# A change to a kernel

A Trainium2 kernel in raw Bass. Each change is traced through the code before it is run; then its result is given, and at the end why.

## The inputs

From the reference program:

~~~python
D_MODEL = 1024
BATCH = 1
SEQ = 256
DEPTH = 2
GRID_W = 64
CTX_LEN = 256
N_MOD = 9
D_FF = 2816
RMS_EPS = 1e-6
NEG_INF = -1e30
ROPE_THETA = 10000.0
N_MIX_GROUPS = 4
GROUP_W = D_MODEL // N_MIX_GROUPS
MIX_W = N_MIX_GROUPS * GROUP_W
MLA_HEADS = 4
MLA_NOPE = 64
MLA_ROPE = 32
MLA_V = GROUP_W // MLA_HEADS
MLA_Q_LORA = 256
MLA_KV_LORA = 128
MLA_QBLK = 128
NAT_HEADS = 4
NAT_HD = GROUP_W // NAT_HEADS
NAT_KR = 8
NAT_KC = 16
GDN_HEADS = 4
GDN_DK = 64
GDN_DV = GROUP_W // GDN_HEADS
GDN_CHUNK = 64
SSM_HEADS = 4
SSM_P = GROUP_W // SSM_HEADS
SSM_GROUPS = 2
SSM_STATE = 128
SSM_CHUNK = 128
CONV_K = 5
MLA_COLS = MLA_Q_LORA + MLA_KV_LORA + MLA_ROPE
NAT_COLS = 3 * GROUP_W
GDN_QK = GDN_HEADS * GDN_DK
GDN_QKV = 2 * GDN_QK + GDN_HEADS * GDN_DV
GDN_COLS = GDN_QKV + GROUP_W + 4 * GDN_HEADS
SSM_XBC = GROUP_W + 2 * SSM_GROUPS * SSM_STATE
SSM_COLS = GROUP_W + SSM_XBC + 2 * SSM_HEADS
IN_COLS = MLA_COLS + NAT_COLS + GDN_COLS + SSM_COLS
~~~

The reference program's inputs, by name, type and shape:

~~~text
x: float32 [1, 256, 1024]
c: float32 [1, 1024]
ctx: float32 [1, 256, 1024]
c_ctx: float32 [1024]
w_mod: float32 [2, 1024, 9216]
b_mod: float32 [2, 9216]
norm_g: float32 [2, 6, 1024]
ffn1_w1: float32 [2, 1024, 2816]
ffn1_w3: float32 [2, 1024, 2816]
ffn1_w2: float32 [2, 2816, 1024]
ffn2_w1: float32 [2, 1024, 2816]
ffn2_w3: float32 [2, 1024, 2816]
ffn2_w2: float32 [2, 2816, 1024]
w_in: float32 [2, 1024, 3256]
w_out: float32 [2, 1024, 1024]
mla_gq: float32 [2, 256]
mla_gkv: float32 [2, 128]
mla_wuq: float32 [2, 256, 384]
mla_wukv: float32 [2, 128, 512]
mla_gout: float32 [2, 256]
nat_rpb: float32 [2, 4, 15, 31]
nat_gout: float32 [2, 256]
gdn_conv_w: float32 [2, 5, 768]
gdn_a_log: float32 [2, 2, 4]
gdn_dt_bias: float32 [2, 2, 4]
gdn_gnorm: float32 [2, 64]
ssm_conv_w: float32 [2, 5, 768]
ssm_conv_b: float32 [2, 768]
ssm_a_log: float32 [2, 2, 4]
ssm_dt_bias: float32 [2, 2, 4]
ssm_d: float32 [2, 4]
ssm_gnorm: float32 [2, 256]
~~~

## The kernel

This version passes the check below. Parts that the changes do not touch are left out, as marked.

~~~python
from contextlib import ExitStack
import numpy as np
# ... lines 3 to 14 stand in the diff
C_IDENT, C_ONES, C_TRI, C_NEG, C_HALF, C_NATM = 0, 128, 256, 512, 768, 896
C_COS, C_SIN, C_ROT, C_SEL, C_LEV = 960, 1216, 1472, 1504, 1506
# ... lines 17 to 29 left out
    first = np.clip(q - window // 2, 0, grid_w - window)
# ... lines 31 to 53 left out
def trunk(nc, out, consts, x, c, ctx, c_ctx, w_mod, b_mod, norm_g, ffn1_w1, ffn1_w3, ffn1_w2,
# ... lines 55 to 57 left out
    LAYERS, D, _ = w_in.shape
    KC = D // P
    FF = ffn1_w1.shape[2]
    FB = FF // P
    LAT, CTX = x.shape[1], ctx.shape[1]
    T = LAT + CTX
    HALF = CTX
    assert LAT == CTX == 256 and D == 1024 and FF == 2816
    NMOD = w_mod.shape[2] // D
    NH = 4
# ... lines 68 to 96 stand in the diff
        gpre = sb("gpre", [P, 3, KC, 2])
        gpost = sb("gpost", [P, 3, KC, 2])
        scT = sb("scT", [P, KC, 2])
        epsc = sb("epsc", [P, 2])
# ... lines 101 to 103 left out
        small = sb("small", [P, 64])
        mlaw = sb("mlaw", [P, 2 * 384 + 512])
        ps = [es.enter_context(nc.psum_tensor(f"bank{b}", [P, 512], F32)) for b in range(8)]
        sems = {}
        def sem(name):
            if name not in sems:
                sems[name] = es.enter_context(nc.semaphore(name))
            return sems[name]
        ident = cst[:, C_IDENT:C_IDENT + P]
# ... lines 113 to 118 left out
        def view(at, *shape, parts=slice(0, P)):
            n = int(np.prod(shape))
            v = arena[parts, at:at + n]
            if len(shape) == 1:
                return v
# ... lines 124 to 135 stand in the diff
        dtr = view(8256, NT, 8)
        cT = view(8288, 3, T)
        krT = view(9824, T)
        nqkT = view(10336, 4, T)
        natv = view(12384, NT, 256)
        cin = view(13408, 12, 2, 260)
        ATT = 13408
# ... lines 143 to 150 left out
        natb = view(ATT + 9216, 2, NH, 256)
# ... lines 152 to 181 left out
        uTf = uT[:, :, :].rearrange("p k t -> p (k t)")
        PARAM_DMAS = 7 + LAYERS * 17
        def rows(w):
            return w.rearrange("(k p) n -> p k n", p=P)
        weights_landed = [sem(f"weights_landed{s}") for s in range(RING)]
# ... lines 187 to 198 stand in the diff
                count[0] += 1
                eng.drain().then_inc(met, 1)
                eng.wait_ge(met, 4 * count[0])
            return meet
        def linked(eng, s):
            count = [0]
            def link(ins):
                count[0] += 1
                ins.then_inc(s, 1)
# ... lines 208 to 213 stand in the diff
        x_ready, x_squared, x_scaled = sem("x_ready"), sem("x_squared"), sem("x_scaled")
# ... lines 215 to 243 stand in the diff
        def tile_of(d, n):
            return n if d == 0 else B_TILE[n]
        def att_units(l):
            tiles = range(NT) if l < LAYERS - 1 else (2, 3)
# ... lines 248 to 255 stand in the diff
            return [2 * h + i for h in hs for i in range(2)]
        SUBS = ((0, False), (1, True), (2, True))
        block = es.enter_context(nc.Block())
        @block.sync
# ... lines 260 to 299 stand in the diff
                sp.dma_start(xin[:, t, :], src).then_inc(params_in, 16)
            sp.dma_start(crow[0:8, :], c_ctx.rearrange("(k p) -> k p", p=P)).then_inc(params_in, 16)
            sp.dma_start(crow[8:16, :], c[0].rearrange("(k p) -> k p", p=P)).then_inc(params_in, 16)
            dmas = 7
            for l in range(LAYERS):
# ... lines 305 to 317 left out
                for at, gp, sp_ in ((0, gdn_dt_bias, ssm_dt_bias), (16, gdn_a_log, ssm_a_log)):
                    for kind, par in enumerate((gp, sp_)):
                        dst = gpar[:, l, at:at + 16].rearrange("p (d k h) -> p d k h", d=2, k=2)[:, :, kind, :]
                        rows_of.append((dst, par[l].partition_broadcast(P)))
                rows_of.append((gpar[:, l, 32:36], ssm_d[l].partition_broadcast(P)))
                for dst, src in rows_of:
                    sp.dma_start(dst, src).then_inc(params_in, 16)
                dmas += len(rows_of)
# ... lines 326 to 355 stand in the diff
        @block.tensor
        def _(pe):
            meet = meeting(pe)
            def landed(n, turn=0):
                pe.wait_ge(weights_landed[n % RING], 32 * (n // RING + 1) + 32 * turn)
            def setup():
# ... lines 362 to 367 left out
                pe.transpose(ps[1][:, 0:16], crow[0:16, :], ident[0:16, 0:16]).then_inc(setup_t, 1)
                for m in range(KC):
                    if m >= 6:
                        pe.wait_ge(setup_copied, m - 5)
                    for t in range(NT):
                        last = pe.transpose(ps[(2 + m) % 8][:, t * P:(t + 1) * P],
# ... lines 374 to 390 stand in the diff
                        last = pe.matmul(ps[6][:, t:t + 1], src(m)[:, t * P:(t + 1) * P], ones[:, 0:1],
# ... lines 392 to 394 left out
                for t in tiles:
                    last = pe.matmul(ps[5][:, t * P:(t + 1) * P], rst[:, t:t + 1].to_broadcast([P, P]),
                                     ident, start=True, stop=True)
                last.then_inc(rms_spread, 1)
            def prenorm(l, j, hs):
                pe.wait_ge(x_squared, 8 * (3 * l + j + 1))
                norm(6 * l + 2 * j, lambda m: sq[:, m, :], KC, tiles_of(hs))
# ... lines 402 to 440 stand in the diff
                        landed(n0 + j)
                        piece = j
                    pw = IN_PIECES[j][1]
                    wv = ring[:, (n0 + j) % RING, 0:KC * pw].rearrange("p (k n) -> p k n", k=KC)
# ... lines 445 to 457 left out
                    if n + 1 == NU or UNITS[n + 1][1] != j:
                        pe.drain().then_inc(pieces_done, 1)
# ... lines 460 to 699 left out
            def scan_out(l):
                pe.wait_ge(sem("scan_normed"), l + 1)
                for b, src in enumerate((o_tm, o_tm, y_tm, y_tm)):
                    for t in tiles_of(halves(l, True)):
                        last = pe.transpose(ps[b][:, t * P:(t + 1) * P],
                                            src[:, t, (b % 2) * P:(b % 2 + 1) * P], ident)
# ... lines 706 to 721 stand in the diff
            def store():
# ... lines 723 to 757 left out
        def _(act):
# ... lines 759 to 761 left out
            def setup():
# ... lines 763 to 768 left out
                A(scT[:, :, :].rearrange("p k v -> p v k"), ps[1][:, 0:16].rearrange("p (v k) -> p v k", v=2),
                  ACT.Silu).then_inc(setup_copied, 1)
                for m in range(KC):
                    act.wait_ge(setup_t, 3 + m)
# ... lines 773 to 780 stand in the diff
                A(std[:, a:b], ps[6][:, a:b], ACT.Sqrt, bias=epsc[:, 0:1], scale=1.0 / D).then_inc(rms_ready, 1)
            def prenorm(l, j, hs):
                t0 = HALF * hs[0]
                p = 3 * l + j
                for m in range(KC):
                    if p:
# ... lines 787 to 818 stand in the diff
                    bank = ps[n % 4]
                    scale = 1.0
                    if to == "cin":
                        dst, src = cin[:, b, :, 2:258], bank[:, :].rearrange("p (s n) -> p s n", s=2)
                    elif to == "krT":
                        dst, src = krT[64:96, :], bank[64:96, :]
# ... lines 825 to 830 left out
                    A(dst, src, ACT.Copy, scale=scale).then_inc(proj_copied, 1)
# ... lines 832 to 893 left out
            def invert(l):
                for t in range(NT):
# ... lines 896 to 901 left out
                    for s in range(1, N_LEVELS):
                        c0 = w0 * N_LEVELS + 2 * s
                        for d in range(2):
                            act.wait_ge(sem("p1_ready"), c0 + d + 1)
                            A(P1[:, d, :], ps[2 + d][:, :], ACT.Copy).then_inc(sem("p1_copied"), 1)
            def scan(l):
# ... lines 908 to 918 left out
                t0 = HALF * halves(l, True)[0]
                for b in range(4):
# ... lines 921 to 931 stand in the diff
                    A(view(i * 512, 512), ps[i][:, :], ACT.Copy).then_inc(sem("out_copied"), 1)
            setup()
# ... lines 934 to 939 stand in the diff
                prenorm(l, 1, both)
# ... lines 941 to 947 left out
                invert(l)
# ... lines 949 to 956 stand in the diff
            store()
        @block.vector
        def _(dve):
# ... lines 960 to 963 left out
            def wide(a, n):
                return a.unsqueeze(len(a.shape)).to_broadcast([*a.shape, n])
            def heads(a):
                return a.rearrange("p (h n) -> p h n", h=NH)
# ... lines 968 to 979 stand in the diff
                    def part(i):
                        return modT[:, (3 * j + i) * KC:(3 * j + i + 1) * KC, :]
                    g = [wide(prm[:, l, 72 + (2 * j + i) * KC:72 + (2 * j + i + 1) * KC], 2) for i in range(2)]
                    STT(gpre[:, j], part(1), 1.0, g[0], ALU.add, ALU.mult)
                    last = STT(gpost[:, j], part(2), 1.0 if j == 1 else 0.5, g[1], ALU.mult, ALU.mult)
                link(last)
                V.memset(small[:, 58:59], 0.0).then_inc(mod_ready, 1)
            def norm(n, tiles):
                dve.wait_ge(rms_ready, n + 1)
                a, b = tiles[0], tiles[-1] + 1
                V.reciprocal(rst[:, a:b], std[:, a:b]).then_inc(rstd_ready, 1)
                dve.wait_ge(rms_spread, n + 1)
            def prenorm(l, j, hs):
# ... lines 993 to 1008 stand in the diff
                TT(yacc[:, at[1]:T], yacc[:, at[1]:T], ysq[:, at[1]:T], ALU.add).then_inc(y_summed, 1)
            def postnorm(l, j, hs, y):
                t0 = HALF * hs[0]
                q = 3 * l + j
                norm(6 * l + 2 * j + 1, tiles_of(hs))
                for m in range(KC + 1):
                    if m < KC:
                        TT(y(m), y(m), ps[5][:, t0:T], ALU.mult).then_inc(y_scaled, 1)
                    if m:
                        dve.wait_ge(y_scaled, 8 * q + m)
                        for h in hs:
                            o = slice(h * HALF, (h + 1) * HALF)
                            a = h * HALF - t0
                            last = STT(xT[:, m - 1, o], y(m - 1)[:, a:a + HALF], gpost[:, j, m - 1, h:h + 1],
                                       xT[:, m - 1, o], ALU.mult, ALU.add)
# ... lines 1024 to 1044 stand in the diff
                for b in range(12):
                    dve.wait_ge(proj_copied, NU * l + CIN_UNIT[b] + 1)
                    dst = convT[:, b, :].rearrange("p (s n) -> p s n", s=2)
# ... lines 1048 to 1055 left out
            def mla_prep(l):
                dve.wait_ge(sem("c_std"), l + 1)
                V.reciprocal(rst[:, 0:8], std[:, 0:8]).then_inc(sem("c_rstd"), 1)
# ... lines 1059 to 1293 left out
            def add_out(n, ts, out_tm, from_state, within, tmp, egc, done):
# ... lines 1295 to 1307 left out
                last.then_inc(done, 1)
            def out_proj(l, hs):
                t0 = HALF * hs[0]
# ... lines 1311 to 1317 stand in the diff
            neg_a()
# ... lines 1319 to 1324 stand in the diff
                conv(l)
# ... lines 1326 to 1332 left out
                meet()
# ... lines 1334 to 1339 stand in the diff
        def _(pool):
# ... lines 1341 to 1347 left out
            for l in range(LAYERS):
                pool.wait_ge(u_dve, 8 * (3 * l + 2))
                G.memset(cin[:, :, :, 0:2], 0.0)
                G.memset(cin[:, :, :, 258:260], 0.0).then_inc(pads_zero, 1)
# ... lines 1352 to 1414 left out
~~~

## The check

Each version is built for the chip and then run in the instruction-level simulator with its race detector on. The run must end, and the outputs must be finite and agree with the reference within bounds. A version can fail by a data race, a semaphore race, a deadlock, NaN or inf, wrong values, a read of memory that it has not written, or a refusal by the build. The simulator fills memory that was never written with NaN and refuses most reads of bytes that still belong to an earlier tile.

## Change 1, to the kernel above

~~~diff
--- before.py
+++ after.py
@@ -3,12 +3,13 @@
 import concourse.bass as bass
 from concourse import mybir
 F32 = mybir.dt.float32
+F32R = mybir.dt.float32r
 ALU = mybir.AluOpType
 ACT = mybir.ActivationFunctionType
 AX = mybir.AxisListType.X
 P = 128
-RING = 3
-SLOT = 8 * 528
+RING = 4
+SLOT = 8 * 272
 EPS = 1e-6
 NEG = -1e30
 N_LEVELS = 7
@@ -68,29 +69,36 @@
     ROWS, RW = 4, 64
     NT = T // P
     MLA_SCALE, NAT_SCALE, GDN_SCALE = 96 ** -0.5, 64 ** -0.5, 64 ** -0.5
-    MOD_PIECES = NMOD * D // 512
-    UP_PIECES = FF // 256
-    DOWN_PIECES = KC
-    IN_PIECES = [(1184, 512), (1696, 528), (2224, 512), (2736, 520), (0, 416), (416, 512), (928, 256)]
-    OUT_PIECES = 2
+    PARTS = 2
+    HB = FB // PARTS
+    MOD_PIECES = NMOD * D // 256
+    IN_PIECES = [(1184, 256), (1440, 256), (1696, 256), (1952, 272), (2224, 256), (2480, 256), (2736, 256),
+                 (2992, 264), (0, 256), (256, 160), (416, 256), (672, 256), (928, 256)]
+    OUT_PIECES = D // 256
+    FFN_PIECES = [(f"{way}{part}", count) for part in range(PARTS) for way, count in (("up", HB), ("down", KC))]
     stages = []
     for l in range(LAYERS):
-        stages += [("mod", l, MOD_PIECES), ("up0", l, UP_PIECES), ("down0", l, DOWN_PIECES),
-                   ("in", l, len(IN_PIECES)), ("out", l, OUT_PIECES),
-                   ("up1", l, UP_PIECES), ("down1", l, DOWN_PIECES)]
-    FIRST_PIECE, n = {}, 0
-    for name, l, count in stages:
-        FIRST_PIECE[name, l] = n
-        n += count
+        stages += [(("mod", l), MOD_PIECES, False)]
+        stages += [((f"{name}", l, 0), count, True) for name, count in FFN_PIECES]
+        stages += [(("in", l), len(IN_PIECES), False), (("out", l), OUT_PIECES, False)]
+        stages += [((f"{name}", l, 1), count, True) for name, count in FFN_PIECES]
+    FIRST_PIECE, SPLITS_BEFORE, n_split = {}, [], 0
+    for name, count, is_split in stages:
+        FIRST_PIECE[name] = len(SPLITS_BEFORE)
+        for _ in range(count):
+            SPLITS_BEFORE.append(n_split if is_split else None)
+            n_split += is_split
     es = ExitStack()
     with es:
+        ARENA = 29184
         def sb(name, shape):
             return es.enter_context(nc.sbuf_tensor(name, shape, F32))
+        arena_at = -(-nc.sbuf_base // 32) * 32
+        arena = sb("arena", [P, ARENA])
         cst = sb("cst", [P, C_END])
         xT = sb("xT", [P, KC, T])
         uT = sb("uT", [P, KC, T])
         ring = sb("ring", [P, RING, SLOT])
-        arena = sb("arena", [P, 25696])
         prm = sb("prm", [P, LAYERS, 196])
         gpar = sb("gpar", [P, LAYERS, 36])
         modT = sb("modT", [P, NMOD * KC, 2])
@@ -124,12 +132,16 @@
             names = "abcd"[:len(shape)]
             return v.rearrange(f"p ({' '.join(names)}) -> p {' '.join(names)}",
                                **{k: s for k, s in zip(names, shape)})
-        hT = view(0, FB, T)
-        sq = view(FB * T, KC, T)
-        FT = FB * T + KC * T
-        silu_t = view(FT, 2, T)
-        ysq = view(FT + 1024, T)
-        yacc = view(FT + 1536, T)
+        def rounded(name, at, *shape):
+            return nc.alloc_sbuf_tensor_at(name, [P, *shape], F32R, offset=arena_at + 4 * at)
+        uh, ul = rounded("uh", 0, KC, T), rounded("ul", 4096, KC, T)
+        wh, wl = rounded("wh", 8192, 2, 2048), rounded("wl", 12288, 2, 2048)
+        hh, hl = rounded("hh", 16384, HB, T), rounded("hl", 22016, HB, T)
+        sq = view(16384, KC, T)
+        silu_t = view(27648, 2, T)
+        ysq = silu_t[:, 0, :]
+        yacc = view(28672, T)
+        mod_rows = [view(27648 + 256 * b, 256, parts=slice(0, 2)) for b in range(2)]
         convT = view(0, 12, T)
         zgG = view(6144, NT, 272)
         zgS = view(7232, NT, 256)
@@ -187,12 +199,15 @@
         met = sem("met")
         def landed(eng, n0, j, turns=0):
             eng.wait_ge(weights_landed[(n0 + j) % RING], 32 * ((n0 + j) // RING + 1) + 32 * turns)
-        def over_pieces(eng, count, body):
-            with eng.Fori(0, count // RING) as turn:
+        def over_pieces(eng, count, body, peel=0, last=1):
+            turns = (count - last) // RING
+            for p in range(peel * RING):
+                body(p // RING, p % RING, p)
+            with eng.Fori(peel, turns) as turn:
                 for j in range(RING):
-                    body(turn, j)
-            for j in range(count % RING):
-                body(count // RING, j)
+                    body(turn, j, None)
+            for p in range(turns * RING, count):
+                body(turns, p - turns * RING, p)
         def meeting(eng):
             count = [0]
             def meet():
@@ -208,6 +223,10 @@
                 eng.wait_ge(s, count[0])
             return link
         pieces_done = sem("pieces_done")
+        wh_ready, wl_ready = sem("wh_ready"), sem("wl_ready")
+        uh_ready, ul_ready = sem("uh_ready"), sem("ul_ready")
+        hh_ready, hl_ready = sem("hh_ready"), sem("hl_ready")
+        row_copied, row_turned = sem("row_copied"), sem("row_turned")
         params_in, mla_w_in, nat_bias_in = sem("params_in"), sem("mla_w_in"), sem("nat_bias_in")
         setup_t, setup_copied = sem("setup_t"), sem("setup_copied")
         mod_ready = sem("mod_ready")
@@ -215,29 +234,24 @@
         u_dve, u_act = sem("u_dve"), sem("u_act")
         sums_ready, rms_ready, rstd_ready, rms_spread = (
             sem("sums_ready"), sem("rms_ready"), sem("rstd_ready"), sem("rms_spread"))
-        even_up, silu_done, gated = sem("even_up"), sem("silu_done"), sem("gated")
+        w1_done, silu_done, gated = sem("w1_done"), sem("silu_done"), sem("gated")
         y_mixed, y_copied, y_sq, y_summed, y_scaled = (
             sem("y_mixed"), sem("y_copied"), sem("y_sq"), sem("y_summed"), sem("y_scaled"))
         proj_ready, proj_copied, pads_zero, conv_done, conv_act = (
             sem("proj_ready"), sem("proj_copied"), sem("pads_zero"), sem("conv_done"), sem("conv_act"))
         UNITS = []
-        for b in range(4):
-            UNITS.append(("fm", 0, b * P, P, ("cin", b)))
-        for b in range(2):
-            UNITS.append(("fm", 1, b * P, P, ("cin", 4 + b)))
-        UNITS += [(t, 1, 256, 272, ("zgG", t)) for t in range(NT)]
-        UNITS += [(t, 2, 0, 256, ("zgS", t)) for t in range(NT)]
-        for b in range(2):
-            UNITS.append(("fm", 2, 256 + b * P, P, ("cin", 6 + b)))
-        for b in range(4):
-            UNITS.append(("fm", 3, b * P, P, ("cin", 8 + b)))
-        UNITS += [(t, 3, 512, 8, ("dtr", t)) for t in range(NT)]
-        for b in range(3):
-            UNITS.append(("fm", 4, b * P, P, ("cT", b)))
-        UNITS.append(("fm", 4, 384, 32, ("krT", 0)))
-        for b in range(4):
-            UNITS.append(("fm", 5, b * P, P, ("nqkT", b)))
-        UNITS += [(t, 6, 0, 256, ("natv", t)) for t in range(NT)]
+        for j in range(3):
+            UNITS += [("fm", j, b * P, P, ("cin", 2 * j + b)) for b in range(2)]
+        UNITS += [(t, 3, 0, 272, ("zgG", t)) for t in range(NT)]
+        UNITS += [(t, 4, 0, 256, ("zgS", t)) for t in range(NT)]
+        for j in range(3):
+            UNITS += [("fm", 5 + j, b * P, P, ("cin", 6 + 2 * j + b)) for b in range(2)]
+        UNITS += [(t, 7, 256, 8, ("dtr", t)) for t in range(NT)]
+        UNITS += [("fm", 8, b * P, P, ("cT", b)) for b in range(2)]
+        UNITS += [("fm", 9, 0, P, ("cT", 2)), ("fm", 9, P, 32, ("krT", 0))]
+        for j in range(2):
+            UNITS += [("fm", 10 + j, b * P, P, ("nqkT", 2 * j + b)) for b in range(2)]
+        UNITS += [(t, 12, 0, 256, ("natv", t)) for t in range(NT)]
         NU = len(UNITS)
         CIN_UNIT = {d[1]: n for n, (_, _, _, _, d) in enumerate(UNITS) if d[0] == "cin"}
         B_TILE = (1, 0, 3, 2)
@@ -248,8 +262,10 @@
             return [(mx, t, h) for mx in range(2) for t in tiles for h in range(NH)]
         ATT_BEFORE = [sum(len(att_units(i)) for i in range(l)) for l in range(LAYERS + 1)]
         NLV = N_LEVELS - 1
-        Y_BANKS = (4, 5, 7)
-        Y_CREDIT, GATE_CREDIT = 3, 2
+        Y_BANKS = (4, 7)
+        Y_CREDIT, GATE_CREDIT = 2, 2
+        def y_before(l, j):
+            return (2 * PARTS + 1) * KC * l + (0, PARTS * KC, (PARTS + 1) * KC)[j]
         def halves(l, after):
             return (0, 1) if l < LAYERS - 1 or not after else (1,)
         def tiles_of(hs):
@@ -260,40 +276,46 @@
         def _(sp):
             def piece(n, turn, srcs):
                 if n >= RING:
-                    sp.wait_ge(pieces_done, n - RING + 1 + RING * turn)
+                    before = SPLITS_BEFORE[n - RING]
+                    if before is None:
+                        sp.wait_ge(pieces_done, n - RING + 1 + RING * turn)
+                    else:
+                        sp.wait_ge(wl_ready, before + 1 + RING * turn)
                 for dst, src in srcs:
                     sp.dma_start(dst, src).then_inc(weights_landed[n % RING], 16)
             def cols(n, k, w):
                 return ring[:, n % RING, 0:k * w].rearrange("p (k w) -> p k w", k=k)
             def stage(n0, count, srcs):
+                for j in range(RING):
+                    piece(n0 + j, 0, srcs(j, n0 + j))
                 whole = count // RING
-                if n0 == 0:
-                    for j in range(RING):
-                        piece(j, 0, srcs(j, j))
+                if whole > 1:
                     with sp.Fori(0, whole - 1) as turn:
-                        for j in range(RING):
-                            piece(RING + j, turn, srcs(turn * RING + RING + j, j))
-                else:
-                    with sp.Fori(0, whole) as turn:
-                        for j in range(RING):
+                        for j in range(RING, 2 * RING):
                             piece(n0 + j, turn, srcs(turn * RING + j, n0 + j))
-                for j in range(count % RING):
-                    piece(n0 + whole * RING + j, 0, srcs(whole * RING + j, n0 + whole * RING + j))
+                for j in range(whole * RING, count):
+                    piece(n0 + j, 0, srcs(j, n0 + j))
             def mod_srcs(wm):
                 def srcs(p, n):
-                    dst = cols(n, KC, 512)
-                    return [(dst[:, h:h + 4, :], wm[:, h:h + 4, bass.ds(p * 512, 512)]) for h in (0, 4)]
+                    dst = cols(n, KC, 256)
+                    return [(dst[:, h:h + 4, :], wm[:, h:h + 4, bass.ds(p * 256, 256)]) for h in (0, 4)]
                 return srcs
-            def up_srcs(w1, w3):
+            def up_srcs(w1, w3, part):
                 def srcs(p, n):
-                    dst = ring[:, n % RING, 0:4096].rearrange("p (w k n) -> p w k n", w=2, k=KC)
-                    return [(dst[:, i], w[:, :, bass.ds(p * 256, 256)]) for i, w in enumerate((w1, w3))]
+                    dst = ring[:, n % RING, 0:2048].rearrange("p (w k n) -> p w k n", w=2, k=KC)
+                    return [(dst[:, i], w[:, :, bass.ds(p * P + part * HB * P, P)])
+                            for i, w in enumerate((w1, w3))]
                 return srcs
-            def down_srcs(w2):
+            def down_srcs(w2, part):
                 def srcs(p, n):
-                    dst = cols(n, FB, P)
-                    return [(dst[:, h:h + 11, :], w2[:, h:h + 11, bass.ds(p * P, P)]) for h in (0, 11)]
+                    dst = cols(n, HB, P)
+                    return [(dst[:, a:b, :], w2[:, part * HB + a:part * HB + b, bass.ds(p * P, P)])
+                            for a, b in ((0, 6), (6, HB))]
                 return srcs
+            def ffn(l, f, w1, w3, w2):
+                for part in range(PARTS):
+                    stage(FIRST_PIECE[f"up{part}", l, f], HB, up_srcs(rows(w1[l]), rows(w3[l]), part))
+                    stage(FIRST_PIECE[f"down{part}", l, f], KC, down_srcs(rows(w2[l]), part))
             sp.dma_start(cst[:, :], consts[:, :]).then_inc(params_in, 16)
             for t in range(NT):
                 src = (ctx if t < 2 else x)[0, (t % 2) * P:(t % 2 + 1) * P, :]
@@ -326,30 +348,30 @@
             assert dmas == PARAM_DMAS
             for l in range(LAYERS):
                 stage(FIRST_PIECE["mod", l], MOD_PIECES, mod_srcs(rows(w_mod[l])))
-                stage(FIRST_PIECE["up0", l], UP_PIECES, up_srcs(rows(ffn1_w1[l]), rows(ffn1_w3[l])))
-                stage(FIRST_PIECE["down0", l], DOWN_PIECES, down_srcs(rows(ffn1_w2[l])))
-                sp.dma_start(mlaw[:, 0:768].rearrange("p (k n) -> p k n", k=2), rows(mla_wuq[l])
-                             ).then_inc(mla_w_in, 16)
-                sp.dma_start(mlaw[:, 768:1280], mla_wukv[l]).then_inc(mla_w_in, 16)
-                with nc.allow_non_contiguous_dma(reason="Toeplitz expansion of the window bias"):
-                    for t in range(2):
-                        for rq in range(2):
-                            for h in range(NH):
-                                at = ((l * NH + h) * 15 + 7 - (2 * t + rq)) * 31 + 15 - (RW - 1)
-                                src = bass.AP(nat_rpb.tensor, at, [(1, RW), (31, ROWS), (1, RW)])
-                                dst = natb[rq * RW:(rq + 1) * RW, t, h, :].rearrange("p (r k) -> p r k", r=ROWS)
-                                sp.dma_start(dst, src).then_inc(nat_bias_in, 16)
+                ffn(l, 0, ffn1_w1, ffn1_w3, ffn1_w2)
                 wi, wo = rows(w_in[l]), rows(w_out[l])
                 for j, (c0, w) in enumerate(IN_PIECES):
                     n = FIRST_PIECE["in", l] + j
                     dst = cols(n, KC, w)
                     piece(n, 0, [(dst[:, h:h + 4, :], wi[:, h:h + 4, c0:c0 + w]) for h in (0, 4)])
+                    if j != RING:
+                        continue
+                    sp.dma_start(mlaw[:, 0:768].rearrange("p (k n) -> p k n", k=2), rows(mla_wuq[l])
+                                 ).then_inc(mla_w_in, 16)
+                    sp.dma_start(mlaw[:, 768:1280], mla_wukv[l]).then_inc(mla_w_in, 16)
+                    with nc.allow_non_contiguous_dma(reason="Toeplitz expansion of the window bias"):
+                        for t in range(2):
+                            for rq in range(2):
+                                for h in range(NH):
+                                    at = ((l * NH + h) * 15 + 7 - (2 * t + rq)) * 31 + 15 - (RW - 1)
+                                    src = bass.AP(nat_rpb.tensor, at, [(1, RW), (31, ROWS), (1, RW)])
+                                    dst = natb[rq * RW:(rq + 1) * RW, t, h, :].rearrange("p (r k) -> p r k", r=ROWS)
+                                    sp.dma_start(dst, src).then_inc(nat_bias_in, 16)
                 for j in range(OUT_PIECES):
                     n = FIRST_PIECE["out", l] + j
-                    dst = cols(n, KC, 512)
-                    piece(n, 0, [(dst[:, h:h + 4, :], wo[:, h:h + 4, j * 512:(j + 1) * 512]) for h in (0, 4)])
-                stage(FIRST_PIECE["up1", l], UP_PIECES, up_srcs(rows(ffn2_w1[l]), rows(ffn2_w3[l])))
-                stage(FIRST_PIECE["down1", l], DOWN_PIECES, down_srcs(rows(ffn2_w2[l])))
+                    dst = cols(n, KC, 256)
+                    piece(n, 0, [(dst[:, h:h + 4, :], wo[:, h:h + 4, j * 256:(j + 1) * 256]) for h in (0, 4)])
+                ffn(l, 1, ffn2_w1, ffn2_w3, ffn2_w2)
             sp.wait_ge(sem("out_copied"), 4)
             sp.dma_start(out.rearrange("b (t p) n -> p (b t) n", p=P), view(0, 2, D)).then_inc(sem("stored"), 16)
             sp.wait_ge(sem("stored"), 16)
@@ -374,17 +396,26 @@
                                             xin[:, t, m * P:(m + 1) * P], ident)
                     last.then_inc(setup_t, 1)
             def mod(l):
-                n0 = FIRST_PIECE["mod", l]
-                def body(turn, j):
+                n0, m0 = FIRST_PIECE["mod", l], MOD_PIECES * l
+                def turn_row(turn, j, before):
+                    pe.wait_ge(row_copied, m0 + j + 1 + RING * turn)
+                    for b in range(2):
+                        last = pe.transpose(ps[7][:, bass.ds((turn * RING + j) * 4 + 2 * b, 2)],
+                                            mod_rows[before][:, b * P:(b + 1) * P], ident[0:2, 0:2])
+                    last.then_inc(row_turned, 1)
+                def body(turn, j, p):
                     landed(n0 + j, turn)
-                    w = ring[:, (n0 + j) % RING, 0:4096].rearrange("p (k n) -> p k n", k=KC)
-                    for b in range(4):
-                        for k in range(KC):
-                            last = pe.matmul(ps[7][:, bass.ds(turn * (RING * 8) + (j * 4 + b) * 2, 2)],
-                                             w[:, k, b * P:(b + 1) * P], scT[:, k, :],
-                                             start=k == 0, stop=k == KC - 1)
+                    if l or p is None or p >= 2:
+                        pe.wait_ge(row_copied, m0 + j - 1 + RING * turn)
+                    w = ring[:, (n0 + j) % RING, 0:2048].rearrange("p (k n) -> p k n", k=KC)
+                    for k in range(KC):
+                        last = pe.matmul(ps[j % 2][0:2, 0:256], scT[:, k, :], w[:, k, :],
+                                         start=k == 0, stop=k == KC - 1)
                     last.then_inc(pieces_done, 1)
-                over_pieces(pe, MOD_PIECES, body)
+                    if p != 0:
+                        turn_row(turn, j - 1, (j - 1) % 2)
+                over_pieces(pe, MOD_PIECES, body, peel=1, last=0)
+                turn_row(0, MOD_PIECES - 1, 1)
             def norm(n, src, blocks, tiles):
                 for t in tiles:
                     for m in range(blocks):
@@ -402,39 +433,47 @@
             def postnorm(l, j, hs):
                 pe.wait_ge(y_summed, 9 * (3 * l + j + 1))
                 norm(6 * l + 2 * j + 1, lambda m: yacc, 1, tiles_of(hs))
-            def input_ready(l, j, hs):
-                pe.wait_ge(u_dve, 8 * (3 * l + j + 1))
-                if 0 in hs:
-                    pe.wait_ge(u_act, 8 * (3 * l + j + 1))
+            def split_product(bank, w_parts, x_parts, first, last):
+                (w_hi, w_lo), (x_hi, x_lo) = w_parts, x_parts
+                pe.matmul(bank, w_hi, x_hi, start=first, stop=False)
+                pe.matmul(bank, w_hi, x_lo, start=False, stop=False)
+                return pe.matmul(bank, w_lo, x_hi, start=False, stop=last)
             def ffn(l, f, hs):
                 t0 = HALF * hs[0]
-                u, d = FIRST_PIECE[f"up{f}", l], FIRST_PIECE[f"down{f}", l]
-                i, q = 2 * l + f, 3 * l + 2 * f
-                input_ready(l, 2 * f, hs)
-                def up(turn, j):
-                    landed(u + j, turn)
-                    w = ring[:, (u + j) % RING, 0:4096].rearrange("p (w k n) -> p w k n", w=2, k=KC)
-                    for b in range(2):
-                        pe.wait_ge(gated, FB * i + 2 * j + b - 1 + GATE_CREDIT + turn * (2 * RING))
-                        for g in range(2):
+                i = 2 * l + f
+                y0 = y_before(l, 2 * f)
+                for part in range(PARTS):
+                    u, d = FIRST_PIECE[f"up{part}", l, f], FIRST_PIECE[f"down{part}", l, f]
+                    g0 = FB * i + HB * part
+                    def up(turn, j, p):
+                        b = (u + j) % 2
+                        pe.wait_ge(wl_ready, SPLITS_BEFORE[u] + j + 1 + turn * RING)
+                        pe.wait_ge(gated, g0 + j - 1 + GATE_CREDIT + turn * RING)
+                        for g, done in ((0, w1_done), (1, pieces_done)):
                             for k in range(KC):
-                                last = pe.matmul(ps[2 * b + g][:, t0:T], w[:, g, k, b * P:(b + 1) * P],
-                                                 uT[:, k, t0:T], start=k == 0, stop=k == KC - 1)
-                        last.then_inc(even_up if b == 0 else pieces_done, 1)
-                over_pieces(pe, UP_PIECES, up)
-                pe.wait_ge(gated, GATE_CREDIT + FB * (i + 1))
-                def down(turn, j):
-                    landed(d + j, turn)
-                    w = ring[:, (d + j) % RING, 0:FB * P].rearrange("p (k n) -> p k n", k=FB)
-                    pe.wait_ge(y_copied, 8 * q + j + 1 - 3 + Y_CREDIT + turn * RING)
-                    for k in range(FB):
-                        last = pe.matmul(ps[Y_BANKS[j]][:, t0:T], w[:, k, :], hT[:, k, t0:T],
-                                         start=k == 0, stop=k == FB - 1)
-                    last.then_inc(pieces_done, 1)
-                over_pieces(pe, DOWN_PIECES, down)
+                                if part == 0 and j == 0 and g == 0:
+                                    pe.wait_ge(ul_ready, KC * i + k + 1)
+                                ws = slice((g * KC + k) * P, (g * KC + k + 1) * P)
+                                last = split_product(ps[2 * (j % 2) + g][:, t0:T], (wh[:, b, ws], wl[:, b, ws]),
+                                                     (uh[:, k, t0:T], ul[:, k, t0:T]), k == 0, k == KC - 1)
+                            last.then_inc(done, 1)
+                    over_pieces(pe, HB, up)
+                    def down(turn, j, p):
+                        b = (d + j) % 2
+                        pe.wait_ge(wl_ready, SPLITS_BEFORE[d] + j + 1 + turn * RING)
+                        pe.wait_ge(y_copied, y0 + KC * part + j - 1 + Y_CREDIT + turn * RING)
+                        for k in range(HB):
+                            if j == 0:
+                                pe.wait_ge(hl_ready, g0 + k + 1)
+                            ws = slice(k * P, (k + 1) * P)
+                            last = split_product(ps[Y_BANKS[j % 2]][:, t0:T], (wh[:, b, ws], wl[:, b, ws]),
+                                                 (hh[:, k, t0:T], hl[:, k, t0:T]), k == 0, k == HB - 1)
+                        last.then_inc(pieces_done, 1)
+                    over_pieces(pe, KC, down)
             def proj(l):
                 n0 = FIRST_PIECE["in", l]
-                input_ready(l, 1, (0, 1))
+                pe.wait_ge(u_dve, 8 * (3 * l + 2))
+                pe.wait_ge(u_act, 8 * (3 * l + 2))
                 piece = None
                 for n, (kind, j, c0, w, _) in enumerate(UNITS):
                     if j != piece:
@@ -706,16 +745,15 @@
                     last.then_inc(sem("scan_feature_major"), 1)
             def out_proj(l, hs):
                 t0 = HALF * hs[0]
-                q = 3 * l + 1
                 for j in range(OUT_PIECES):
                     n = FIRST_PIECE["out", l] + j
                     landed(n)
-                    w = ring[:, n % RING, 0:4096].rearrange("p (k n) -> p k n", k=KC)
-                    for b in range(4):
-                        m = 4 * j + b
-                        pe.wait_ge(y_copied, 8 * q + m + 1 - 3 + Y_CREDIT)
+                    w = ring[:, n % RING, 0:2048].rearrange("p (k n) -> p k n", k=KC)
+                    for b in range(2):
+                        m = 2 * j + b
+                        pe.wait_ge(y_copied, y_before(l, 1) + m - 1 + Y_CREDIT)
                         for k in range(KC):
-                            last = pe.matmul(ps[Y_BANKS[m % 3]][:, t0:T], w[:, k, b * P:(b + 1) * P],
+                            last = pe.matmul(ps[Y_BANKS[m % 2]][:, t0:T], w[:, k, b * P:(b + 1) * P],
                                              uT[:, k, t0:T], start=k == 0, stop=k == KC - 1)
                         last.then_inc(y_mixed, 1)
                     pe.drain().then_inc(pieces_done, 1)
@@ -773,8 +811,18 @@
                     A(xT[:, m, :], ps[(2 + m) % 8][:, :], ACT.Copy).then_inc(setup_copied, 1)
                 for l in range(LAYERS):
                     link(A(gpar[:, l, 16:32], gpar[:, l, 16:32], ACT.Exp))
-                for n in range(Y_CREDIT):
-                    A(small[:, 60 + n:61 + n], epsc[:, 0:1], ACT.Copy).then_inc(y_copied, 1)
+            def mod(l):
+                n0, m0 = FIRST_PIECE["mod", l], MOD_PIECES * l
+                def body(turn, j, p):
+                    act.wait_ge(pieces_done, n0 + j + 1 + turn * RING)
+                    if l or p is None or p >= 2:
+                        act.wait_ge(row_turned, m0 + j - 1 + turn * RING)
+                    A(mod_rows[j % 2], ps[j % 2][0:2, 0:256], ACT.Copy).then_inc(row_copied, 1)
+                over_pieces(act, MOD_PIECES, body, peel=1, last=0)
+            def round_piece(n, turn, floats):
+                act.wait_ge(weights_landed[n % RING], 32 * (n // RING + 1) + 32 * turn)
+                act.wait_ge(pieces_done, n - 1 + RING * turn)
+                A(wh[:, n % 2, 0:floats], ring[:, n % RING, 0:floats], ACT.Copy).then_inc(wh_ready, 1)
             def norm(n, tiles):
                 act.wait_ge(sums_ready, n + 1)
                 a, b = tiles[0], tiles[-1] + 1
@@ -787,32 +835,43 @@
                         act.wait_ge(x_ready, 8 * (p - 1) + m + 1)
                     A(sq[:, m, t0:T], xT[:, m, t0:T], ACT.Square).then_inc(x_squared, 1)
                 norm(6 * l + 2 * j, tiles_of(hs))
-                if 0 in hs:
-                    act.wait_ge(mod_ready, l + 1)
-                    for m in range(KC):
+                act.wait_ge(mod_ready, l + 1)
+                for m in range(KC):
+                    if 0 in hs:
                         act.wait_ge(x_scaled, 8 * p + m + 1)
                         A(uT[:, m, 0:CTX], uT[:, m, 0:CTX], ACT.Identity, scale=gpre[:, j, m, 0:1],
                           bias=modT[:, 3 * j * KC + m, 0:1]).then_inc(u_act, 1)
+                    if j != 1:
+                        act.wait_ge(u_dve, 8 * p + m + 1)
+                        if 0 in hs:
+                            act.wait_ge(u_act, 8 * p + m + 1)
+                        A(uh[:, m, t0:T], uT[:, m, t0:T], ACT.Copy).then_inc(uh_ready, 1)
             def postnorm(l, j, hs):
                 norm(6 * l + 2 * j + 1, tiles_of(hs))
             def ffn(l, f, hs):
                 t0 = HALF * hs[0]
-                u, d = FIRST_PIECE[f"up{f}", l], FIRST_PIECE[f"down{f}", l]
                 i = 2 * l + f
-                def up(turn, j):
-                    for b in range(2):
-                        if b == 0:
-                            act.wait_ge(even_up, UP_PIECES * i + j + 1 + turn * RING)
+                for part in range(PARTS):
+                    u, d = FIRST_PIECE[f"up{part}", l, f], FIRST_PIECE[f"down{part}", l, f]
+                    g0 = FB * i + HB * part
+                    def up(turn, j, p):
+                        if p is None or p < HB - 1:
+                            round_piece(u + j + 1, turn, 2048)
                         else:
-                            act.wait_ge(pieces_done, u + j + 1 + turn * RING)
-                        act.wait_ge(gated, FB * i + 2 * j + b - 1 + GATE_CREDIT + turn * (2 * RING))
-                        A(silu_t[:, b, t0:T], ps[2 * b][:, t0:T], ACT.Silu).then_inc(silu_done, 1)
-                over_pieces(act, UP_PIECES, up)
-                def down(turn, j):
-                    act.wait_ge(pieces_done, d + j + 1 + turn * RING)
-                    A(uTf[:, bass.ds(turn * (RING * T) + j * T + t0, T - t0)], ps[Y_BANKS[j]][:, t0:T],
-                      ACT.Copy).then_inc(y_copied, 1)
-                over_pieces(act, DOWN_PIECES, down)
+                            round_piece(d, 0, HB * P)
+                        act.wait_ge(w1_done, g0 + j + 1 + turn * RING)
+                        act.wait_ge(hl_ready, g0 + j - 1 + GATE_CREDIT + turn * RING)
+                        A(silu_t[:, j % 2, t0:T], ps[2 * (j % 2)][:, t0:T], ACT.Silu).then_inc(silu_done, 1)
+                        act.wait_ge(gated, g0 + j + 1 + GATE_CREDIT + turn * RING)
+                        A(hh[:, bass.ds(turn * RING + j, 1), t0:T], silu_t[:, j % 2, t0:T].unsqueeze(1),
+                          ACT.Copy).then_inc(hh_ready, 1)
+                    over_pieces(act, HB, up)
+                    def down(turn, j, p):
+                        if p is None or p < KC - 1:
+                            round_piece(d + j + 1, turn, HB * P)
+                        elif part + 1 < PARTS:
+                            round_piece(d + j + 1 + turn * RING, 0, 2048)
+                    over_pieces(act, KC, down)
             def proj(l):
                 for n, (kind, j, c0, w, (to, b)) in enumerate(UNITS):
                     act.wait_ge(proj_ready, NU * l + n + 1)
@@ -921,11 +980,6 @@
                     act.wait_ge(sem("scan_feature_major"), 4 * l + b + 1)
                     at = (195, 195, 193, 194)[b]
                     A(uT[:, 4 + b, t0:T], ps[b][:, t0:T], ACT.Copy, scale=prm[:, l, at:at + 1])
-            def out_proj(l, hs):
-                t0 = HALF * hs[0]
-                for m in range(KC):
-                    act.wait_ge(y_mixed, 8 * l + m + 1)
-                    A(view(m * T + t0, T - t0), ps[Y_BANKS[m % 3]][:, t0:T], ACT.Copy).then_inc(y_copied, 1)
             def store():
                 for i in range(4):
                     act.wait_ge(sem("out_turned"), i + 1)
@@ -934,6 +988,8 @@
             meet()
             for l in range(LAYERS):
                 both, hs = halves(l, False), halves(l, True)
+                mod(l)
+                round_piece(FIRST_PIECE["up0", l, 0], 0, 2048)
                 prenorm(l, 0, both)
                 ffn(l, 0, both)
                 postnorm(l, 0, both)
@@ -949,8 +1005,8 @@
                 meet()
                 scan(l)
                 meet()
-                out_proj(l, hs)
                 postnorm(l, 1, hs)
+                round_piece(FIRST_PIECE["up0", l, 1], 0, 2048)
                 prenorm(l, 2, hs)
                 ffn(l, 1, hs)
                 postnorm(l, 2, hs)
@@ -968,12 +1024,20 @@
             def setup():
                 V.memset(epsc[:, :], EPS).then_inc(sem("const_set"), 1)
                 for n in range(GATE_CREDIT):
-                    V.memset(small[:, 56 + n:57 + n], 0.0).then_inc(gated, 1)
+                    V.memset(small[:, 52 + n:53 + n], 0.0).then_inc(gated, 1)
+                    V.memset(small[:, 54 + n:55 + n], 0.0).then_inc(hl_ready, 1)
+                for n in range(Y_CREDIT):
+                    V.memset(small[:, 56 + n:57 + n], 0.0).then_inc(y_copied, 1)
+            def split_rest(n, s, floats):
+                dve.wait_ge(wh_ready, s + 1)
+                at = ring[:, n % RING, 0:floats]
+                TT(wl[:, n % 2, 0:floats], at, wh[:, n % 2, 0:floats].bitcast(F32), ALU.subtract
+                   ).then_inc(wl_ready, 1)
             def neg_a():
                 for l in range(LAYERS):
                     link(TS(gpar[:, l, 16:32], gpar[:, l, 16:32], -1.0, None, ALU.mult))
             def mod(l):
-                dve.wait_ge(pieces_done, FIRST_PIECE["mod", l] + MOD_PIECES)
+                dve.wait_ge(row_turned, MOD_PIECES * (l + 1))
                 pm = ps[7][:, 0:2 * NMOD * KC].rearrange("p (m v) -> p m v", v=2)
                 link(TT(modT[:, :, :], pm, wide(prm[:, l, 0:72], 2), ALU.add))
                 for j in range(3):
@@ -993,16 +1057,22 @@
                 t0 = HALF * hs[0]
                 p = 3 * l + j
                 norm(6 * l + 2 * j, tiles_of(hs))
-                for m in range(KC + 1):
+                i = 2 * l + j // 2
+                for m in range(KC + 2):
                     if m < KC:
                         TT(uT[:, m, t0:T], xT[:, m, t0:T], ps[5][:, t0:T], ALU.mult).then_inc(x_scaled, 1)
-                    if m:
+                    if 1 <= m <= KC:
                         dve.wait_ge(x_scaled, 8 * p + m)
                         b = m - 1
                         TS(uT[:, b, CTX:T], uT[:, b, CTX:T], gpre[:, j, b, 1:2],
                            modT[:, 3 * j * KC + b, 1:2], ALU.mult, ALU.add).then_inc(u_dve, 1)
-            def y_block(q, m, at, more=0):
-                dve.wait_ge(y_copied, 8 * q + m + 1 + Y_CREDIT + more)
+                    if m >= 2 and j != 1:
+                        b = m - 2
+                        dve.wait_ge(uh_ready, KC * i + b + 1)
+                        TT(ul[:, b, t0:T], uT[:, b, t0:T], uh[:, b, t0:T].bitcast(F32), ALU.subtract
+                           ).then_inc(ul_ready, 1)
+            def y_block(q, m, y1, at, more=0):
+                dve.wait_ge(y_copied, y1 + Y_CREDIT + more)
                 dve.wait_ge(y_summed, 9 * q + m + 1 + more)
                 TT(ysq[:, at[1]:T], at[0], at[0], ALU.mult).then_inc(y_sq, 1)
                 dve.wait_ge(y_sq, 8 * q + m + 1 + more)
@@ -1024,21 +1094,42 @@
                         last.then_inc(x_ready, 1)
             def ffn(l, f, hs):
                 t0 = HALF * hs[0]
-                u = FIRST_PIECE[f"up{f}", l]
                 i, q = 2 * l + f, 3 * l + 2 * f
-                hf = view(0, FB * T)
-                def up(turn, j):
-                    for b in range(2):
-                        if b == 1:
-                            dve.wait_ge(pieces_done, u + j + 1 + turn * RING)
-                        dve.wait_ge(silu_done, FB * i + 2 * j + b + 1 + turn * (2 * RING))
-                        TT(hf[:, bass.ds(turn * (2 * RING * T) + (2 * j + b) * T + t0, T - t0)],
-                           silu_t[:, b, t0:T], ps[2 * b + 1][:, t0:T], ALU.mult).then_inc(gated, 1)
-                over_pieces(dve, UP_PIECES, up)
-                V.memset(yacc[:, :], 0.0).then_inc(y_summed, 1)
-                def down(turn, j):
-                    y_block(q, j, (uTf[:, bass.ds(turn * (RING * T) + j * T + t0, T - t0)], t0), turn * RING)
-                over_pieces(dve, DOWN_PIECES, down)
+                y0 = y_before(l, 2 * f)
+                for part in range(PARTS):
+                    u, d = FIRST_PIECE[f"up{part}", l, f], FIRST_PIECE[f"down{part}", l, f]
+                    g0 = FB * i + HB * part
+                    def up(turn, j, p):
+                        if p is None or p < HB - 1:
+                            split_rest(u + j + 1, SPLITS_BEFORE[u] + j + 1 + turn * RING, 2048)
+                        else:
+                            split_rest(d, SPLITS_BEFORE[d], HB * P)
+                        dve.wait_ge(pieces_done, u + j + 1 + turn * RING)
+                        dve.wait_ge(silu_done, g0 + j + 1 + turn * RING)
+                        ht = silu_t[:, j % 2, t0:T]
+                        TT(ht, ht, ps[2 * (j % 2) + 1][:, t0:T], ALU.mult).then_inc(gated, 1)
+                        dve.wait_ge(hh_ready, g0 + j + 1 + turn * RING)
+                        at = bass.ds(turn * RING + j, 1)
+                        TT(hl[:, at, t0:T], ht.unsqueeze(1), hh[:, at, t0:T].bitcast(F32), ALU.subtract
+                           ).then_inc(hl_ready, 1)
+                    over_pieces(dve, HB, up)
+                    if part == PARTS - 1:
+                        V.memset(yacc[:, :], 0.0).then_inc(y_summed, 1)
+                    def down(turn, j, p):
+                        if p is None or p < KC - 1:
+                            split_rest(d + j + 1, SPLITS_BEFORE[d] + j + 1 + turn * RING, HB * P)
+                        elif part + 1 < PARTS:
+                            split_rest(d + KC, SPLITS_BEFORE[d] + KC, 2048)
+                        dve.wait_ge(pieces_done, d + j + 1 + turn * RING)
+                        y = uTf[:, bass.ds(turn * (RING * T) + j * T + t0, T - t0)]
+                        bank = ps[Y_BANKS[j % 2]][:, t0:T]
+                        if part == 0:
+                            V.tensor_copy(y, bank).then_inc(y_copied, 1)
+                        else:
+                            TT(y, y, bank, ALU.add).then_inc(y_copied, 1)
+                        if part == PARTS - 1:
+                            y_block(q, j, y0 + KC * part + j + 1, (y, t0), turn * RING)
+                    over_pieces(dve, KC, down)
                 postnorm(l, 2 * f, hs, lambda m: uT[:, m, t0:T])
             def conv(l):
                 dve.wait_ge(pads_zero, l + 1)
@@ -1311,7 +1402,10 @@
                 q = 3 * l + 1
                 V.memset(yacc[:, :], 0.0).then_inc(y_summed, 1)
                 for m in range(KC):
-                    y_block(q, m, (view(m * T + t0, T - t0), t0))
+                    dve.wait_ge(y_mixed, 8 * l + m + 1)
+                    y = view(m * T + t0, T - t0)
+                    V.tensor_copy(y, ps[Y_BANKS[m % 2]][:, t0:T]).then_inc(y_copied, 1)
+                    y_block(q, m, y_before(l, 1) + m + 1, (y, t0))
                 postnorm(l, 1, hs, lambda m: view(m * T + t0, T - t0))
             setup()
             meet()
@@ -1319,6 +1413,7 @@
             for l in range(LAYERS):
                 both, hs = halves(l, False), halves(l, True)
                 mod(l)
+                split_rest(FIRST_PIECE["up0", l, 0], SPLITS_BEFORE[FIRST_PIECE["up0", l, 0]], 2048)
                 prenorm(l, 0, both)
                 ffn(l, 0, both)
                 prenorm(l, 1, both)
@@ -1334,6 +1429,7 @@
                 scan(l)
                 meet()
                 out_proj(l, hs)
+                split_rest(FIRST_PIECE["up0", l, 1], SPLITS_BEFORE[FIRST_PIECE["up0", l, 1]], 2048)
                 prenorm(l, 2, hs)
                 ffn(l, 1, hs)
         @block.gpsimd
~~~

### Trace

1. Hunks in order.
 - Constants: `F32R` is added, RING goes 3 to 4, and SLOT 4224 to 2176 floats.
 - Piece tables: 256-wide mod/in/out pieces, FFN in PARTS=2 with HB=11, `SPLITS_BEFORE`.
 - Memory: `arena` becomes 29184 floats, and F32R tensors uh, ul, wh, wl, hh, hl alias it; sq, silu_t, ysq and yacc move, and mod_rows is added.
 - `over_pieces` gains `peel` and `last`; new semaphores; UNITS are re-cut; Y_BANKS becomes (4, 7) and `y_before` is added.
 - SP: `piece` waits on `wl_ready` for split pieces; `stage` is rewritten; natb and mlaw loads move to in-piece 4.
 - PE: mod through rows and transposes; FFN by three products; out_proj on two banks.
 - ACT: mod copies, `round_piece`, uh and hh. DVE: wl, ul, hl, bank copies, credits.

2. Space. Ring shrinks from 12672 to 8704 floats and arena grows by 3488, so the net is 480 floats smaller. Ends: uh 4096, ul 8192, wh 12288, wl 16384, hh 16384+5632=22016, hl 27648, silu_t 28672, yacc 29184. The F32R tensors do not overlap one another. Whether `arena` really lands at `arena_at` depends on allocator behaviour that is not printed.

3. `over_pieces`. For 11 pieces, turns=10//4=2, so p=0..7 loop and 8, 9, 10 follow as j=0, 1, 2. For 8, turns=1, with 4..7 following. For mod's 36, four are peeled, the loop runs turns 1..8, and nothing remains. SP's `stage` gives 4+4+3, 4+4 and 4+32. All counts agree.

4. Mod. PE piece j uses bank j%2 and waits `row_copied, m0 + j - 1`, meaning piece j-2 has been copied. ACT waits `row_turned, m0 + j - 1` before reusing mod_rows. At j=0 of turn 1, `turn_row` takes piece 3: it waits for count 4, has row parity (-1)%2=1, and column (4-1)*4=12. Shapes are [2,256] out, then [2,128] to [128,2]. DVE waits `row_turned, MOD_PIECES * (l + 1)`, the full 36. This closes.

5. Can ring slots be overwritten early? SP waits `wl_ready, before + 1` for a split predecessor. DVE increments it only after `wh_ready`, so ACT's read and DVE's read are both over. wh and wl have two buffers: `act.wait_ge(pieces_done, n - 1 + RING * turn)` covers piece n-2, and RING=4 keeps the parity of n fixed across turns. That ordering suffices.

6. Deadlock in up? ACT at j rounds piece j+1 after piece j-1 is done. PE piece j needs wl of piece j, split in body j-1, and `gated, g0 + j - 1 + GATE_CREDIT`, meaning piece j-2 gated. DVE at j needs wh of piece j+1, then piece j. Each wait points backwards, so no cycle forms.

7. Credits. DVE setup adds two each to `gated`, `hl_ready` and `y_copied`. Readers: PE up on `gated` includes `GATE_CREDIT`; ACT's silu wait `hl_ready, g0 + j - 1 + GATE_CREDIT` includes it; ACT's `gated, g0 + j + 1 + GATE_CREDIT` includes it; the `y_copied` waits include `Y_CREDIT`. PE down is the exception: `pe.wait_ge(hl_ready, g0 + k + 1)`.

8. Is that wait short? In layer 0, f=0, part 0, g0=0. `hl_ready` is 2 after setup, so k=0 and k=1 pass at once. At k=10 the wait is 11, and with two credits this means nine real increments: hl[0..8]. hl[9] and hl[10] are not covered by it; the right level for k=10 would be 13.

9. Does another wait close it? PE's down piece 0 first waits `wl_ready, SPLITS_BEFORE[d] + 1`. DVE issues that split (`split_rest(d, ...)`) in up body p=10, after hl[9] but before `TT(ht, ...)` and before the hl[10] subtract. So hl[9] precedes it in the DVE queue, while hl[10] comes after. The `y_copied` wait for j=0 is y0+0-1+2=1, met by the credits alone. PE's own up piece 10 precedes, but it feeds the writer of hl[10] rather than waiting for it.

10. hh[10] has the same exposure. ACT writes it after `gated` for piece 10, and its only path to PE is `hh_ready`, DVE's hl[10], then `hl_ready`=13. PE never waits for 13 before the k=10 products of down piece 0. Hence `(hh[:, k, t0:T], hl[:, k, t0:T])` at k=10 is read with nothing ordering it after ACT's and DVE's writes. Piece 1's wait on the next `wl_ready` comes after hl[10] in DVE order, so only piece 0 suffers.

11. Would values go bad? Thirty products for k=0..9 probably take longer than the multiply, copy and subtract chain, so the numbers may well be right. The ordering is missing regardless of that timing, and it recurs in every part.

12. Remaining places. uT as y in down: ACT's uh read is followed by DVE's `uh_ready` wait, and PE reads uh and ul rather than uT. In part 1, `TT(y, y, bank, ...)` follows a PE product that waited on `y_copied` at real count y0+7+j, which covers the earlier y block. ysq over silu_t: DVE waited `hh_ready` for the last ACT read. sq over hh: ACT writes only after `x_ready`, well past the downs. natb over hl: SP's in-piece 4 first waits for in-piece 0 on PE, after all downs. `y_before` steps 0, 16, 24, 40 match 16+8+16 copies.

13. Operands. ACT and DVE write F32R in SBUF, and DVE reads it back through `bitcast(F32)`. GpSimd gets no PSUM operand. The matmuls write at most 512 fp32, one bank, as the Trainium skill requires. The Trainium skill does not say more about F32R that would refuse these operands.

14. Weighing. The deciding fault is the PE wait on `hl_ready` without the two credits. It is present on every schedule, first in layer 0's first down piece. Nothing earlier in mod or the splits stands out as faulty. The forecast is a data race on hh[10] and hl[10] between PE's read and the ACT and DVE writes. A read of unwritten memory is the less likely form, since it would need PE to outrun the chain in time.

Verdict before the run: it fails with a data race (chance of passing: 7 in 100).

### Result

The version failed with a data race.

~~~text
RaceCondition: Single-core race (core 0)
READ(hh_53) without proper synchronization with prior op WRITE(hh_53) which is Activation instruction #107, but this READ is only synchronized with Activation instructions through #105.
Prior Instruction I-11400 : ACT Activation wait:S[gated]>=13 out=[dt.float32r@hh_53_set+5120:[[5632, 128], [1, 512]]] in=[dt.float32@arena_set+27648:[[29184, 128], [1, 512]], 0, 1, 0] func=ActivationFunctionType.Copy  update:S[hh_ready]++1
Current Instruction I-1656 :  PE Matmult wait:S[hl_ready]>=11 out=[dt.float32@bank4_set:[[512, 128], [1, 512]]] in=[dt.float32r@hh_53_set+5120:[[5632, 128], [1, 512]], dt.float32r@wh_51_set+3328:[[4096, 128], [1, 128]]] start_tensor_calc=False stop_tensor_calc=False tile_size=(128, 128) tile_position=(0, 0) 
~~~

## Trying a fix

Steps 8 to 10 found this fault. WRITE(hh_53) at offset 5120 is hh[10], on `gated` >= 13 = 0+10+1+2. The PE read is k=10, waiting `hl_ready` >= 11 where two credits require 13. Its `wl_ready` wait orders it only through the rounding of piece d, which is #105.

~~~diff
--- before.py
+++ after.py
@@ -465,5 +465,5 @@
                         for k in range(HB):
                             if j == 0:
-                                pe.wait_ge(hl_ready, g0 + k + 1)
+                                pe.wait_ge(hl_ready, g0 + k + 1 + GATE_CREDIT)
                             ws = slice(k * P, (k + 1) * P)
                             last = split_product(ps[Y_BANKS[j % 2]][:, t0:T], (wh[:, b, ws], wl[:, b, ws]),
~~~

At k=10 PE now waits for g0+13, reached exactly when DVE has written hl[10], which itself follows ACT's hh[10]. DVE issues that write before its down loop and needs no down product for it, so no cycle arises, and the count is reachable in both parts. The other printed credit waits already carry their credits. The remaining risk is a fault later in the run, such as arena reuse around left-out lines or float32r accuracy. Chance of passing: 84 in 100.

The patched version passed the check.

The run confirms that the one added term removes the reported race and that no other fault follows it in the check; the patched version was not run on a chip. The patch cures the fault. It gives up only the start of the k=10 products before their operands exist, since the earlier blocks were already ordered by the `wl_ready` wait. The other printed waits on pre-credited counts include their credits, so no second place needs mending.

## Why change 1 failed

The rule that decides the case is that a wait that stands for a number of real increments, on a semaphore that setup has pre-incremented, must add those credits to its target. It comes from the code: `act.wait_ge(hl_ready, g0 + j - 1 + GATE_CREDIT + turn * RING)` keeps it.

Before the change, `pe.wait_ge(gated, GATE_CREDIT + FB * (i + 1))` stood ahead of the down pieces, so every gated block of `hT` was written before PE read it. The change replaced it with per-block waits that leave the credits out.

On a chip nothing orders the pair either. The Trainium skill's page on the architecture says engines synchronize only through semaphores. About thirty products for k=0..9 may hide it; not run.

The trace in hindsight. Steps 8 to 10 decided it, and they hold: step 8 gives the count, step 9 the reach of the `wl_ready` wait, and step 10 extends the fault from `hl` to `hh`, the tensor that the message names. That the first report falls on k=10 agrees with step 9's finding that the earlier blocks are covered. Step 2 left the placement of `arena` open as unprinted; the patched version passed with it as it is. Step 11, on the values, was a guess and no run tests it. The trace named no second fault, and the patched version showed none.

To carry over. When setup pre-increments a semaphore as credits, list every wait on it, including those of another engine that uses the same count as data-ready, and check that each target is the real count it needs plus the credits; test the indices that no other wait covers, here the last one.
